# Hybrid state-space and attention block with a squared-ReLU MLP

A Trainium2 kernel in Tile, and a series of changes to it. Each change is traced through the code, then its result is given.

The kernel treats 2048 tokens as two halves of 1024, each passing through input projections, a chunked state-space scan, windowed attention, output projections and an MLP. Weights and activations are split into high and low float32r parts, and `mm3` forms each product with three matmuls. `Gemms` keeps a list of projection units whose matmuls fill gaps left by the scan and the attention, while the MLP uses seven block products per column block and `ff2` gathers them from PSUM into `s.acc`. `last_rows` sums the squares kept in `s.osq` and, when it is given `h`, in `s.sq`, turns them into a scale per token, and scales and stores `s.acc`. The scheduler derives semaphores and slot waits from the tile accesses, and most pools are opened and closed by hand so that later tiles reuse earlier memory.

## The inputs

The reference program's inputs, by name, type and shape:

~~~text
x: float32 [1, 2048, 1024]
norm_mix_w: float32 [1, 1024]
w_in: float32 [1, 1024, 4112]
rel_bias: float32 [1, 513, 8]
conv_w: float32 [1, 4, 1536]
conv_b: float32 [1, 1536]
dt_bias: float32 [1, 16]
a_log: float32 [1, 16]
d_skip: float32 [1, 16]
ssd_norm_w: float32 [1, 1024]
w_out: float32 [1, 1536, 1024]
norm_mlp_w: float32 [1, 1024]
w_ff1: float32 [1, 1024, 4096]
w_ff2: float32 [1, 4096, 1024]
norm_final_w: float32 [1024]
~~~

## The kernel

This version passes the check below. Parts that the changes do not touch are left out, as marked.

~~~python
from contextlib import ExitStack
import concourse.bass as bass
import concourse.tile as tile
from concourse import mybir
from concourse.masks import make_identity
from concourse._compat import with_exitstack
F = mybir.dt.float32
R = mybir.dt.float32r
AF = mybir.ActivationFunctionType
ALU = mybir.AluOpType
PSUM = bass.MemoryType.PSUM
DRAM = bass.MemoryType.DRAM
TC = dict(schedule_with_timeline_sim=True)
P = 128
D = 1024
T = 2048
TH = 1024
NKT = D // P
HEADS = 8
FF = 4096
EPS = 1e-5
C_MIX, C_MLP, C_FIN, C_SSD, C_CW, C_CB, C_DS, C_AL, C_DTB = 0, 8, 16, 24, 32, 80, 92, 100, 116
NPAR = 120
FILL_0, FILL_1, FILL_A, FILL_Y = 3000, 4800, 880, 2100
FIRST = 2000
XB = 2
DT1, DT1B, DT2 = 32000, 10000, 5000
SSD0 = 13000
AHEAD, SKIP = 3, 2
HEAD = ((0, 512), (512, 1024))
W1, SQ = 7, 4
PA = {"P1": "A11", "P2": "A12", "P3": "S4", "P4": "A22", "P5": "S1", "P6": "S2", "P7": "S3"}
PB = {"P1": "B11", "P2": "B21", "P3": "B22", "P4": "T4", "P5": "T1", "P6": "T2", "P7": "T3"}
ON = {"P2": "P1", "P3": "P5", "P4": "P7"}
BLK = ("A21", "A22", "A11", "A12")
SUMS = {"B11": 0, "B22": 1, "T1": 2, "T3": 3, "B21": 4, "T2": 5, "T4": 6}
# ... lines 37 to 40 left out
FREED = (4, 5, 0, 2, 3, 1, 7, 6)
class Gemms:
    def __init__(self, load, split):
        self.load_, self.split_ = load, split
        self.units, self.at, self.gen = [], 0, None
        self.raw, self.w = {}, {}
        self.limit, self.due, self.held = None, 0, []
        self.horizon = 0
    def add(self, src, fn):
        self.units.append((src, fn))
    def load(self, i):
        if i < self.horizon and i not in self.raw and self.units[i][0] is not None:
            self.raw[i] = self.load_(self.units[i][0])
    def split(self, i):
        if i < self.horizon and i not in self.w and self.units[i][0] is not None:
            self.load(i)
            self.w[i] = self.split_(self.raw[i])
# ... lines 58 to 74 left out
    def fill(self, ns):
        self.due += ns
        while self.due > 0 and self.at < self.limit:
            self.due -= self.step() or 0
        self.due = min(self.due, 0)
    def finish(self, n):
        self.due = 0
        while self.at < n:
            self.step()
    def hold(self):
        while self.step() is not None:
            pass
        self.held.append(self.gen)
        self.gen = None
        self.at += 1
    def weave(self, n):
        for i in range(self.at, self.at + n):
            self.split(i)
        self.load(self.at + n)
        self.load(self.at + n + 1)
        gens = [self.units[i][1](*self.w.get(i, ())) for i in range(self.at, self.at + n)]
        yield
        left = list(gens)
        while left:
            left = [gen for gen in left if next(gen, None) is not None]
            yield
        for i in range(n):
            self.split(self.at + n + i)
        self.held += gens
        self.at += n
    def release(self, order=None):
        for i in order or range(len(self.held)):
            for _ in self.held[i]:
                pass
        self.held = []
@with_exitstack
def hymba(ctx, tc, xT, win, wdt, wout, w1, w2, par, rel, out):
# ... lines 112 to 114 left out
    def open_pool(name, side="left", space=None):
        es = ExitStack()
        kw = dict(name=name, bufs=1, reuse_waits="tile")
        if space is not None:
            kw["space"] = space
        else:
            kw["side"] = side
        return es, es.enter_context(tc.tile_pool(**kw))
    def bsl(b, n=512):
        return slice(b * n, (b + 1) * n)
    const = ctx.enter_context(tc.tile_pool(name="const", bufs=1, side="right"))
    wp = ctx.enter_context(tc.tile_pool(name="wp", bufs=1, side="right"))
    wq = ctx.enter_context(tc.tile_pool(name="wq", bufs=1, side="left"))
    dt_pool = ctx.enter_context(tc.tile_pool(name="dtp", bufs=1, side="right"))
    dram = ctx.enter_context(tc.tile_pool(name="dram", bufs=1, space=DRAM))
    def stream(src=None, shape=(P, TH), name="strm"):
        t = wp.tile(list(shape), F, name=name, tag="strm", bufs=2)
        if src is not None:
            sp.dma_start(t, src)
        return t
    ident = const.tile([P, P], F, name="ident")
    make_identity(nc, ident)
    ones = const.tile([P, P], F, name="ones")
    pool.memset(ones, 1.0)
    tri = const.tile([P, P], F, name="tri")
# ... lines 140 to 142 left out
    pr = const.tile([P, NPAR], F, name="pr")
    hcw = const.tile([P, 60], F, name="hcw")
    nmlp = const.tile([P, 8], F, name="nmlp")
    nega = const.tile([P, 16], F, name="nega")
    halo = const.tile([P, 12, 3], F, name="halo")
    pool.memset(halo, 0.0)
    state = [const.tile([P, 512], F, name=f"state{g}") for g in range(2)]
    def w_tile(name):
        return wq.tile([P, 8, P], R, name=name, tag="w", bufs=8)
    def parts(t):
        return t[:, 0], t[:, 1]
    h_d = dram.tile([2, NKT, P, TH], F, name="h_d")
    y_d = dram.tile([2, 8, P, TH], F, name="y_d")
    a_d = dram.tile([2, 4, P, TH], F, name="a_d")
    x_d = dram.tile([NKT, P, TH], F, name="x_d")
    f_d = dram.tile([2, 4, 7, P, 4, 512], F, name="f_d")
    k_d = dram.tile([4, P, 2, 512], F, name="k_d")
    v_d = dram.tile([4, P, 4 * 256], F, name="v_d")
    cs_d = dram.tile([2, P, P], F, name="cs_d")
    def load_small():
        sp.dma_start(pr, par)
        act.activation(hcw, pr[:, C_CW:C_CW + 60], AF.Copy, scale=0.5)
        act.activation(nmlp, pr[:, C_MLP:C_MLP + 8], AF.Copy, scale=-1.0)
    def load_wd(s):
        wdtr = stream(wdt, (P, NKT, 16), "wdtr")
        wd = s.wd = dt_pool.tile([P, NKT, 48], R, name="wd")
        act.activation(wd[:, :, 0:16], wdtr, AF.Copy)
        act.activation(wd[:, :, 16:32], wdtr, AF.Copy, scale=0.0)
        dve.tensor_tensor(wd[:, :, 32:48], wdtr, wd[:, :, 0:16].bitcast(F), op=ALU.subtract)
    def split(hi, lo, raw):
        act.activation(hi, raw, AF.Copy)
        dve.tensor_tensor(lo, raw, hi.bitcast(F), op=ALU.subtract)
    def w_load(src):
        raw = wp.tile([P, 8, P], F, name="wraw", tag="wraw", bufs=2)
        sp.dma_start(raw, src)
        return raw
    def w_split(raw):
        hi, lo = w_tile("whi"), w_tile("wlo")
        split(hi, lo, raw)
        return hi, lo
    gm = Gemms(w_load, w_split)
    MM = 213
    def mm3(ps, terms, first=True, last=True, on=False):
        n = 3 * len(terms)
        i = 0
        for (wh, wl, xh, xl) in terms:
            for a, b in ((wh, xh), (wh, xl), (wl, xh)):
                pe.matmul(ps, a, b, start=(first and i == 0), stop=(last and i == n - 1),
                          skip_group_check=on)
                i += 1
            yield 3 * MM
    def rsqrt(v, r, t):
# ... lines 195 to 199 left out
        dve.tensor_tensor(r, r, t, op=ALU.mult)
    def split_scaled(src, w, hi, lo):
        act.activation(hi, src, AF.Copy, scale=w)
        dve.scalar_tensor_tensor(lo, src, w, hi.bitcast(F), op0=ALU.mult, op1=ALU.subtract)
# ... lines 204 to 207 left out
        def splits():
            for hi, lo in pairs:
                split(hi, lo, lo.bitcast(F))
                yield
        return pairs, splits()
    def x_tiles(s):
        return [s.xp.tile([P, 2, TH], R, name="x", tag="x", bufs=NKT) for _ in range(NKT)]
    def norm_rows(p_, ss, n, tp, q=None, scale=1.0 / D):
        sums = p_[:, 504:512] if p_.shape[1] == 512 else p_[:, 1016:1024]
        ss = ss if isinstance(ss, list) else [ss]
        for i, part in enumerate(ss):
            for t in range(n):
                pe.matmul(sums[:, t:t + 1], part[:, bsl(t, P)], ones[:, 0:1], start=(i == t == 0),
                          stop=(i == len(ss) - 1 and t == n - 1))
        v, r, t_, dg = tp(n)
        if q is None:
            dve.tensor_scalar(v, sums[:, 0:n], scale, EPS, op0=ALU.mult, op1=ALU.add)
        else:
            dve.tensor_tensor(v, sums[:, 0:n], q[0], op=ALU.mult)
            dve.tensor_scalar(v, v, scale, EPS, op0=ALU.mult, op1=ALU.add)
        act.activation(r, v, AF.Sqrt)
        dve.reciprocal(r, r)
        dve.tensor_tensor(t_, r, r, op=ALU.mult)
        dve.tensor_tensor(t_, t_, v, op=ALU.mult)
        dve.tensor_scalar(t_, t_, -0.5, 1.5, op0=ALU.mult, op1=ALU.add)
        if q is not None:
            dve.tensor_tensor(r, r, q[1], op=ALU.mult)
        dve.tensor_tensor(r, r, t_, op=ALU.mult)
        dve.tensor_tensor(dg, ident.unsqueeze(1).broadcast_to([P, n, P]),
                          r.unsqueeze(2).broadcast_to([P, n, P]), op=ALU.mult)
        yield
        dg = dg.rearrange("p a b -> p (a b)")
        for c in range(0, n * P, 512):
            w = min(512, n * P - c)
            pe.matmul(p_[:, c:c + w], ones, dg[:, c:c + w], start=True, stop=True)
        yield p_
    class H:
        pass
    hs = [H(), H()]
    def x_terms(s, wh, wl, c):
        return [(wh[:, kt, :], wl[:, kt, :], s.xh[kt][:, c], s.xl[kt][:, c]) for kt in range(NKT)]
    def cuts(s, ranges=((0, 512), (512, TH))):
        return [(c0 // 512, slice(c0 % 512, (c1 - 1) % 512 + 1), slice(c0, c1)) for c0, c1 in ranges]
    def in_proj(s, wh, wl, read, hold=None, ranges=((0, 512), (512, TH))):
        ps = {}
        wide = s.ps.tile([P, 2, 512], F, name="mw", tag="A", bufs=2) if hold == "A" else None
        for b, pc, c in cuts(s, ranges):
            if b not in ps:
                ps[b] = wide[:, b, :] if hold == "A" else s.ps.tile([P, 512], F, name="mm", tag="mm", bufs=2)
# ... lines 257 to 263 left out
    def u_dt(s):
        def fn():
            s.dtr = stream(None, (16, TH), "dtr")
            ps = {}
            for b, pc, c in cuts(s, s.head):
                if b not in ps:
                    ps[b] = s.ps.tile([P, 512], F, name="mm", tag="mm", bufs=2)
# ... lines 271 to 279 left out
    def u_conv(s, ci, keep):
        def fn(wh, wl):
            us = []
            def read(b, p_):
                if b == 0:
                    us.append(s.sa.tile([P, 1028], F, name="u", tag="u", bufs=2))
                    dve.tensor_copy(us[0][:, 0:3], halo[:, ci, :])
                act.activation(us[0][:, 3 + 512 * b:515 + 512 * b], p_, AF.Copy)
# ... lines 288 to 294 left out
            if ci < 8:
                o = s.sa.tile([P, TH], F, name="xs", tag="xs", bufs=8)
            else:
                o = s.sw.tile([P, TH], F, name="bc", tag="bc", bufs=4)
# ... lines 299 to 303 left out
            th = s.sa.tile([P, TH], F, name="th", tag="th", bufs=2)
# ... lines 305 to 308 left out
    def u_z(s, g, j):
        def fn(wh, wl):
            if g == 0:
                o = s.xs[0][j]
            elif j < 2:
                o = s.sw.tile([P, TH], F, name="sz", tag="bc", bufs=4)
            else:
                o = s.sa.tile([P, TH], F, name="sz", tag="xs", bufs=8)
            def read(b, p_):
                th = s.sw.tile([P, 512], F, name="zt", tag="yt", bufs=3)
# ... lines 319 to 330 left out
    def squares(s, g):
        xs = s.xs[g]
        s.yacc = s.sa.tile([P, 1028], F, name="yacc", tag="u", bufs=2)[:, :TH]
        act.activation(s.yacc, xs[0], AF.Square)
        for j in range(1, 4):
            sq = s.sa.tile([P, TH], F, name="ysq", tag="th", bufs=2)
            act.activation(sq, xs[j], AF.Square)
            dve.tensor_tensor(s.yacc, s.yacc, sq, op=ALU.add)
    def group_norm(s, g):
        xs = s.xs[g]
        r = s.sa.tile([P, 1028], F, name="yr", tag="u", bufs=2)[:, :TH]
        v = s.sw.tile([P, TH], F, name="rv", tag="rn", bufs=1)
        for b in range(2):
            p_ = s.ps.tile([P, 512], F, name="sB", tag="B", bufs=2)
            pe.matmul(p_, ones, s.yacc[:, bsl(b)], start=True, stop=True)
            dve.tensor_scalar(v[:, bsl(b)], p_, 1.0 / 512, EPS, op0=ALU.mult, op1=ALU.add)
        t = s.sa.tile([P, TH], F, name="rt", tag="th", bufs=2)
# ... lines 348 to 352 left out
    def u_group_norm(s, g):
        def fn():
            group_norm(s, g)
            yield 1800
        return fn
    def u_q(s, p):
        def fn(wh, wl):
            def read(b, p_):
                if b == 0:
                    s.qh[p] = [s.aw.tile([P, TH], R, name="qhh", tag="q", bufs=6) for _ in range(2)]
                    s.ql[p] = [s.aw.tile([P, TH], R, name="qll", tag="q", bufs=6) for _ in range(2)]
# ... lines 364 to 373 left out
    def u_k(s, p):
        def fn(wh, wl):
            def read(b, p_):
                if b == 0:
                    s.ks[p] = [s.kp.tile([P, 1536], R, name="ks", tag="ks", bufs=3) for _ in range(2)]
# ... lines 379 to 392 left out
    def u_v(s, p):
        def fn(wh, wl):
            vfs = []
            def read(b, p_):
                vf = s.al.tile([P, 512], F, name="vf", tag="vf", bufs=2)
                act.activation(vf, p_, AF.Copy)
                vfs.append(vf)
            yield from in_proj(s, wh, wl, read, "A" if p == 0 else None)
            vt = s.vt[p] = s.aw.tile([P, 12, 2, 2, 64], R, name="vt", tag="vt", bufs=2)
# ... lines 402 to 404 left out
            for b in range(2):
                vp = s.ps.tile([P, 512], F, name="sB", tag="B", bufs=2)
# ... lines 407 to 416 left out
    def u_wo_y(s, d):
        def fn(wh, wl):
            hx = stream(xT[d * P:(d + 1) * P, s.t0:s.t0 + TH])
            def terms(b, js):
                return [(wh[:, i, :], wl[:, i, :], s.ym[i][0][:, bsl(b)], s.ym[i][1][:, bsl(b)]) for i in js]
            ps = [s.ps.tile([P, 512], F, name="mm", tag="mm", bufs=2) for _ in range(2)]
# ... lines 423 to 435 left out
    def u_wo_a(s, dd):
        def fn(wh, wl):
            hs_, X = [], {n: (s.X[n][0][:, dd, :], s.X[n][1][:, dd, :]) for n in s.X}
            def tmp(name):
                return s.mp.tile([P, 512], F, name=name, tag="xt", bufs=5)
            def parts_of(n, src, w):
                split_scaled(src, w, *X[n])
            for z in range(2):
# ... lines 444 to 446 left out
                else:
                    hx = s.vp.tile([P, TH], F, name="hx", tag="h", bufs=2)
                    sp.dma_start(hx, h_d[s.hf, d])
                p_ = s.ps.tile([P, 2, 512], F, name="mf", tag="M", bufs=4)
# ... lines 451 to 480 left out
    def sum_a(n, o, v):
        a, b, op = {"S1": ("A21", "A22", ALU.add), "S2": ("S1", "A11", ALU.subtract),
                    "S3": ("A21", "A11", ALU.subtract), "S4": ("A12", "S2", ALU.subtract)}[n]
        o = {"S1": o, "S2": v.get("S1"), "S3": v.get("A21"), "S4": v.get("S2")}[n]
        dve.tensor_tensor(o, v[a], v[b], op=op)
        v[n] = o
    class Step1:
        def __init__(self, s, mp):
            self.s, self.mp, self.t, self.v = s, mp, {}, {}
        def load(self, i):
            raw = w_load(w1[self.mp, i]).rearrange("p (a b) c -> p a (b c)", a=2)
            self.v.update(zip((("A21", "A11"), ("A22", "A12"))[i], parts(raw)))
        def tile(self, n):
            self.t[n] = w_tile("w1").rearrange("p (a b) c -> p a (b c)", a=2)
        def split(self, n):
            if n[0] == "S":
                sum_a(n, self.s.vp.tile([P, 512], F, name="s1", tag="s1", bufs=1) if n == "S1" else None, self.v)
            if n not in self.t:
                self.tile(n)
            split(*parts(self.t[n]), self.v[n])
        def step(self, k):
            if k == 1:
                self.tile("S2")
            else:
                for n in {0: ("A11",), 2: ("S1", "S2"), 3: ("S3",), 4: ("A12",), 5: ("S4",), 6: ("A22",)}[k]:
                    self.split(n)
    def ff1(s, w, nw):
        for mp in range(16):
            nnw = Step1(s, mp + 2) if mp < 14 else None
            bank = {}
            def product(p, js):
                b = bank.get(ON.get(p, p))
                new = b is None
                if new:
                    b = bank[p] = s.ps.tile([P, 512], F, name="fb", tag="F", bufs=8)
                (wh, wl), (xh, xl) = parts(w.t[PA[p]]), s.X[PB[p]]
                for _ in mm3(b, [(wh[:, bsl(j, P)], wl[:, bsl(j, P)], xh[:, j, :], xl[:, j, :]) for j in js],
                             p not in ON and js[0] == 0, js[-1] == 3, p in ON):
                    pass
# ... lines 520 to 522 left out
            st = s.fw.tile([P, 8, 512], F, name="st", tag="st", bufs=2)
            a11, a22, t1, t3, a21, t2, t4, a12 = (st[:, i, :] for i in range(8))
            u = s.fw.tile([P, 512], F, name="u", tag="u", bufs=2)
            def square(o, x):
                act.activation(o, x, AF.Relu)
                act.activation(o, o, AF.Square)
# ... lines 529 to 559 left out
    def ff2(s):
        vs, ws, aa = [{} for _ in range(4)], {}, {}
        order = [(c, p) for c in range(4) for p in (ORD2F, ORD2, ORD2, ORD2L)[c]]
        def tile_w(c, n):
            i = (4 * c + BLK.index(n)) % 5
            vs[c][n] = s.f2.tile([P, 4, 512], F, name="w2", **(dict(tag="rb", bufs=2) if i < 2 else
                                                             dict(tag="ra", bufs=3)))
        def load_w(c, n, dps=slice(0, 4)):
            sp.dma_start(vs[c][n][:, dps, :], w2[c, BLK.index(n)][:, dps, :])
        def tile_s(c):
            vs[c]["S1"] = s.f2.tile([P, 4, 512], F, name="ws", tag="ws", bufs=1)
        def tile_wl(q):
            ws[q] = ([w_tile("w2h").rearrange("p (a b) c -> p a (b c)", a=2) for _ in range(2)],
                     s.f2.tile([P, 4, 512], R, name="wl", tag="wl", bufs=2))
# ... lines 574 to 587 left out
        def tile_a(q):
            aa[q] = [None, s.f2.tile([P, 4, 512], R, name="al", tag="al", bufs=3)]
        def load_a(q, js=slice(0, 4)):
            if q < len(order):
                c, p = order[q]
                if q:
                    tile_a(q)
                sp.dma_start(aa[q][1][:, js, :].bitcast(F), f_d[s.hf, c, SUMS[PB[p]]][:, js, :])
        def split_a(q):
            if q < len(order):
                if q:
                    aa[q][0] = s.f2.tile([P, 4, 512], R, name="ah", tag="ah", bufs=2)
                for js in (slice(0, 4),) if q else (slice(0, 2), slice(2, 4)):
                    hi, lo = (t[:, js, :] for t in aa[q])
                    split(hi, lo, lo.bitcast(F))
        def bank_of(c, p):
            if c == 0:
                return "N" if p == "P5" else "M"
            return "MN"[(c + ("P6", "P7" if c < 3 else "P1").count(p)) % 2]
        for n in ("A11", "A12", "A21", "A22"):
            tile_w(0, n)
        vs[0]["S1"] = s.f2.tile([P, 4, 512], F, name="ws", tag="ws", bufs=1)
        tile_a(0)
        aa[0][0] = s.f2.tile([P, 4, 512], R, name="ah", tag="ah", bufs=2)
        tile_wl(0)
        for h in (slice(0, 2), slice(2, 4)):
            load_w(0, "A11", h)
            load_a(0, h)
# ... lines 616 to 621 left out
        load_w(0, "A22")
        bank = {}
        for q, (c, p) in enumerate(order):
            k = q % 7
# ... lines 626 to 629 left out
            if c < 3:
                for n in ({0: BLK[:1], 5: BLK[1:2], 6: BLK[2:]} if c == 0 else
                          {0: BLK[:1], 3: BLK[1:2], 5: BLK[2:]}).get(k, ()):
                    tile_w(c + 1, n)
                    load_w(c + 1, n)
            ah, al = aa[q]
            def product(g, js, c=slice(0, 512)):
                if p not in ON and js[0] == 0 and c.start == 0:
                    bank[p, g] = s.ps.tile([P, 2, 512], F, name="mf", tag=bank_of(*order[q]), bufs=2)
                b = bank[ON.get(p, p), g]
                wh, wl = ws[q][0][g], ws[q][1][:, 2 * g:2 * g + 2, :]
                for z in range(2):
                    for _ in mm3(b[:, z, c], [(wh[:, z, bsl(j, P)], wl[:, z, bsl(j, P)], ah[:, j, c], al[:, j, c])
                                              for j in js], p not in ON and js[0] == 0, js[-1] == 3, p in ON):
                        pass
                return b
            if q == len(order) - 1:
                if s.hf == 0:
                    banks = [product(g, range(4)) for g in range(2)]
                    for g in range(2):
                        yield 3, 7, g
                        o = s.acc[:, 2 * g:2 * g + 2, 1, 0, :]
                        tc.keep_in_program_order(dve.tensor_tensor(o, banks[g], o, op=ALU.add))
                        last_squares(s, g, 1, 0)
                else:
                    s.sq = [stream(None, (P, 2, 512), "osq") for _ in range(2)]
                    for h in range(2):
                        cs = bsl(h, 256)
                        for g in range(2):
                            b = product(g, range(4), cs)
                            for z in range(2):
                                o = s.acc[:, 2 * g + z, 1, 0, cs]
                                dve.tensor_tensor(o, b[:, z, cs], o, op=ALU.add)
                                act.activation(s.sq[g][:, z, cs], o, AF.Square)
                            yield 3, 7 + h, g
                return
            for g in range(2):
                for js in (range(4),) if q else (range(2), range(2, 4)):
                    b = product(g, js)
                dps = slice(2 * g, 2 * g + 2)
                if p in ("P1", "P6"):
                    o = s.accu[:, dps, :]
                else:
                    m, n = {"P2": (0, 0), "P3": (0, 1), "P4": (1, 0), "P5": (1, 1), "P7": (1, 1)}[p]
                    o = s.acc[:, dps, m, n, :]
                if c == 0 and p not in ("P6", "P7"):
                    act.activation(o, b, AF.Copy)
                else:
                    dve.tensor_tensor(o, b, o, op=ALU.add)
                if c == 3 and p in ("P7", "P2"):
                    last_squares(s, g, m, n)
            if c == 3 and p == "P1":
                for m, n in ((1, 1), (0, 1), (1, 0)):
                    o = s.acc[:, :, m, n, :]
                    dve.tensor_tensor(o, o, s.accu, op=ALU.add)
                for g in range(2):
                    last_squares(s, g, 0, 1)
    def last_squares(s, g, m, n):
        if (n, m, g) not in s.osum:
            s.osum.append((n, m, g))
        first = len([x for x in s.osum if x[0] == n]) == 1
        o = s.acc[:, 2 * g:2 * g + 2, m, n, :]
        if first:
            act.activation(s.osq[n], o, AF.Square)
        else:
            sq = stream(None, (P, 2, 512), "osq")
            act.activation(sq, o, AF.Square)
            dve.tensor_tensor(s.osq[n], s.osq[n], sq, op=ALU.add)
    marks = {}
    def mark(hf, name):
        marks[hf, name] = len(gm.units)
    for hf in range(2):
        s = hs[hf]
        s.hf, s.t0 = hf, hf * TH
        s.head = HEAD if hf == 0 else ((0, 512), (512, TH))
        s.xs, s.B, s.C, s.sz = ([], []), [], [], []
# ... lines 706 to 731 left out
    def until(s, name):
        gm.finish(marks[s.hf, name])
    def dt_chain(s):
        def sm(tag, name):
            return dt_pool.tile([P, P], F, name=name, tag=tag, bufs=1)
        dtp = s.ps.tile([P, 512], F, name="sB", tag="B", bufs=2)
        for c in range(8):
            pe.transpose(dtp[:, c * 16:(c + 1) * 16], s.dtr[:, c * P:(c + 1) * P], ident[:16, :16])
        u_ = sm("d0", "dt_u")
        dve.tensor_copy(u_, dtp[:, :P])
        e_ = sm("d1", "dt_e")
        act.activation(e_, u_, AF.Abs)
        act.activation(e_, e_, AF.Exp, scale=-1.0)
        s_ = sm("d2", "dt_s")
        dve.tensor_scalar(s_, e_, 2.0, None, op0=ALU.add)
        dve.reciprocal(s_, s_)
        dve.tensor_tensor(s_, s_, e_, op=ALU.mult)
        s2 = sm("d3", "dt_s2")
        dve.tensor_tensor(s2, s_, s_, op=ALU.mult)
        dve.tensor_scalar(e_, s2, 2.0 / 17.0, 2.0 / 15.0, op0=ALU.mult, op1=ALU.add)
        for n in (13, 11, 9, 7, 5, 3, 1):
            dve.tensor_tensor(e_, e_, s2, op=ALU.mult)
            dve.tensor_scalar(e_, e_, 2.0 / n, None, op0=ALU.add)
        dve.tensor_tensor(e_, e_, s_, op=ALU.mult)
        s.dtt = sm("d4", "dtt")
        dve.scalar_tensor_tensor(s.dtt, u_, 0.0, e_, op0=ALU.max, op1=ALU.add)
        if s.hf == 0:
            tc.keep_in_program_order(act.activation(nega, pr[:, C_AL:C_AL + 16], AF.Exp))
            act.activation(nega, nega, AF.Copy, scale=-1.0)
        da = sm("d3", "at")
        dve.tensor_tensor(da.rearrange("p (c h) -> p c h", h=16), s.dtt.rearrange("p (c h) -> p c h", h=16),
                          nega.unsqueeze(1).broadcast_to([P, 8, 16]), op=ALU.mult)
        yield
        csp = s.ps.tile([P, 512], F, name="sB", tag="B", bufs=2)
        pe.matmul(csp[:, 0:P], tri, da, start=True, stop=True)
        pe.matmul(csp[:, P:2 * P], ones, da, start=True, stop=True)
        s.cst = sm("d0", "cst")
        dve.tensor_copy(s.cst, csp[:, 0:P])
        s.etot = sm("d1", "etot")
        act.activation(s.etot, csp[:, P:2 * P], AF.Exp)
        s.dec = sm("d2", "dec")
        dve.tensor_tensor(s.dec, csp[:, P:2 * P], s.cst, op=ALU.subtract)
        act.activation(s.dec, s.dec, AF.Exp)
        yield
        csT = s.ps.tile([P, 512], F, name="sB", tag="B", bufs=2)
        pe.transpose(csT[:, 0:P], s.cst, ident)
        csr = sm("d3", "csr")
        dve.tensor_copy(csr, csT[:, 0:P])
        sp.dma_start(cs_d[s.hf], csr)
        yield
    def ssd_a(s, g, c):
# ... lines 783 to 787 left out
        E = r.E = sw.tile([P, 8, P], F, name="csb", tag="csb", bufs=3)
        sp.dma_start(E, cs_d[hf, col, :].partition_broadcast(P))
        r.ecs = sw.tile([P, 4, P], F, name="ecs", tag="ecs", bufs=2)
# ... lines 791 to 797 left out
        tp = s.ps.tile([P, 512], F, name="sB", tag="B", bufs=2)
        for j in range(4):
            pe.transpose(tp[:, bsl(j, P)], xs[j][:, ch], ident)
        r.X = sw.tile([P, 8, 64], F, name="X", tag="X", bufs=2)
        dve.tensor_tensor(r.X, tp.rearrange("p (h d) -> p h d", d=64),
                          s.dtt[:, col].unsqueeze(2).broadcast_to([P, 8, 64]), op=ALU.mult)
        sB = s.ps.tile([P, 512], F, name="sB", tag="B", bufs=2)
        pe.transpose(sB[:, 0:P], Bf[:, ch], ident)
        pe.matmul(sB[:, P:2 * P], Bf[:, ch], Cf[:, ch], start=True, stop=True)
        cbm = sw.tile([P, P], F, name="cbm", tag="cbm", bufs=2)
        dve.tensor_tensor(cbm, sB[:, P:2 * P], tri, op=ALU.mult)
        r.Bt = sw.tile([P, P], F, name="Bt", tag="Bt", bufs=2)
# ... lines 810 to 812 left out
        r.Xd = sw.tile([P, 8, 64], F, name="Xd", tag="Xd", bufs=2)
        dve.tensor_tensor(r.Xd, r.X, s.dec[:, col].unsqueeze(2).broadcast_to([P, 8, 64]), op=ALU.mult)
        return r
    def ssd_b(s, g, c, r):
# ... lines 817 to 820 left out
        yp = s.ps.tile([P, 2, 512], F, name="yp", tag="A", bufs=2)
        yd = yp[:, 0, :].rearrange("p (j l) -> p j l", l=P)
        yo = yp[:, 1, :].rearrange("p (j l) -> p j l", l=P)
        t = s.sw.tile([P, 4, P], F, name="yt", tag="yt", bufs=3)
# ... lines 825 to 835 left out
        if not last:
            st = s.ps.tile([P, 512], F, name="sB", tag="B", bufs=2)
# ... lines 838 to 858 left out
    def att_s(s, p, hd, qg, i):
        if qg == 0 and i == 0:
            head = 2 * p + hd
            s.bias = s.al.tile([P, 640], F, name="bias", tag="bias", bufs=2)
# ... lines 863 to 870 left out
        S = s.ps.tile([P, 2, 512], F, name="S", tag="A", bufs=2)
# ... lines 872 to 875 left out
        pt = s.al.tile([P, 640], F, name="pt", tag="pt", bufs=2)
        mx = s.al.tile([P, 1], F, name="mx", tag="mx", bufs=4)
        sm = s.al.tile([P, 1], F, name="sum", tag="sum", bufs=4)
# ... lines 879 to 888 left out
    def att_t(s, i, r):
        pt, nk = r
        if i == 0:
            s.ph = s.kp.tile([P, 4, 5, P], R, name="ph", tag="ph", bufs=1)
            s.pl = s.kp.tile([P, 4, 5, P], R, name="pl", tag="pl", bufs=1)
        n = nk * P
        tp = s.ps.tile([P, 2, 512], F, name="tp", tag="A", bufs=2).rearrange("p a b -> p (a b)")
# ... lines 896 to 901 left out
    def att_v(s, p, hd, qg):
        pv = s.ps.tile([P, 512], F, name="sB", tag="B", bufs=2)
        order = [kb for kb in (4, 3, 5, 2, 6, 1, 7, 0) if kb >= (4 if s.hf == 0 and qg == 0 else 0)]
        z = 0
        for kb in order:
            i0, i1 = max(0, kb - 4), min(3, kb)
            lhsT = s.vt[p][:, 4 * qg + kb, hd, :, :].rearrange("p a d -> p (a d)")
            b0 = i0 * 4 + kb
            for t_ in (s.ph, s.pl):
                rhs = t_.rearrange("p i c k -> p (i c) k")[:, b0:b0 + 4 * (i1 - i0) + 1:4, :]
                pe.matmul(pv[:, i0 * P:(i1 + 1) * P], lhsT, rhs, start=(z == 0), stop=(z == 2 * len(order) - 1))
                z += 1
        vs = s.al.tile([64, 512], F, name="vs", tag="vf", bufs=2)
        act.activation(vs, pv[64:128, :], AF.Copy)
        dve.tensor_tensor(vs, pv[0:64, :], vs, op=ALU.add)
        sp.dma_start(a_d[s.hf, p, 64 * hd:64 * hd + 64, bsl(qg)], vs)
    def open_y(s):
        gm.limit = marks[s.hf, "woy"]
        s.ytiles = x_tiles(s)
        s.ym, s.ysplit = split_loads(lambda: s.ytiles.pop(0), [y_d[s.hf, i] for i in range(8)])
        for _ in range(AHEAD):
            next(s.ysplit)
    def attention(s):
# ... lines 925 to 927 left out
        def fill(ns):
            if s.skip:
                s.skip -= 1
                return
            gm.fill(ns)
            if gm.at >= marks[s.hf, "p3"] and s.ym is None:
                open_y(s)
                s.skip = SKIP
        s.ym, s.skip = None, 0
        for n, b in enumerate(blocks):
            nr = None
            if n + 1 < len(blocks):
                if blocks[n + 1][0] != b[0]:
                    until(s, f"p{b[0] + 1}")
# ... lines 942 to 954 left out
    def last_rows(s, n, p_, h=None):
        nt, t0 = (4, 0) if h is None else (2, 2 * h)
        cs = slice(t0 * P, (t0 + nt) * P)
        def tp(n):
            t = [s.fw.tile([P, 4], F, name="tn", tag="tn", bufs=6)[:, :n] for _ in range(3)]
            return *t, s.fw.tile([P, 4, P], F, name="dg", tag="dg", bufs=2)[:, :n]
        squares = [s.osq[n][:, z, cs] for z in range(2)]
        if h is not None:
            squares += [t[:, z, cs] for t in s.sq for z in range(2)]
        rows = norm_rows(p_, squares, nt, tp,
                         tuple(s.rc[:, i, 4 * n + t0:4 * n + t0 + nt] for i in range(2)))
        yield next(rows)
        r = next(rows)[:, 0:nt * P]
        if s.hf == 0:
            act.activation(s.accu[:, 2 * n, :], r, AF.Copy)
            r = s.accu[:, 2 * n, :]
        yield
        for d in range(NKT):
            o = s.acc[:, d // 2, d % 2, n, cs]
            op = dve.scalar_tensor_tensor(o, o, pr[:, C_FIN + d:C_FIN + d + 1], r, op0=ALU.mult, op1=ALU.mult)
            if s.hf == 0:
                tc.keep_in_program_order(op)
            sp.dma_start(out[d * P:(d + 1) * P, s.t0 + 512 * n + cs.start:s.t0 + 512 * n + cs.stop], o)
            yield
    def mixer(s):
        s.es_s1, s.sa = open_pool(f"ssda{s.hf}", "left")
        s.es_s2, s.sw = open_pool(f"ssdb{s.hf}", "right")
        gm.limit = marks[s.hf, "m0"]
        gm.release()
        if s.hf == 0:
            gm.fill(DT1)
        else:
            gm.fill(DT1B)
        for _ in s.chain:
            gm.fill(DT2)
        until(s, "m0")
        gm.limit = marks[s.hf, "m1"]
        ssd(s, 0, FILL_0)
        until(s, "m1")
        gm.limit = marks[s.hf, "z"]
        ssd(s, 1, FILL_1)
        until(s, "z")
        for j in range(4):
            o = s.xs[1][j]
            dve.scalar_tensor_tensor(o, s.sz[4 + j], 0.5, o, op0=ALU.mult, op1=ALU.mult)
        squares(s, 1)
        gm.hold()
        group_norm(s, 1)
        gm.hold()
        gm.hold()
        s.es_s2.close()
        s.es_s1.close()
        s.es_a2, s.kp = open_pool(f"attb{s.hf}", "left")
        s.es_a1, s.al = open_pool(f"atta{s.hf}", "right")
        s.es_a3, s.aw = open_pool(f"attc{s.hf}", "right")
        gm.limit = marks[s.hf, "p3"]
        gm.release((1, 2, 0))
        gm.fill(FIRST)
        attention(s)
        s.es_a3.close()
        s.es_a1.close()
        s.es_a2.close()
        s.es_v, s.vp = open_pool(f"vp{s.hf}", "right")
        s.es_m, s.mp = open_pool(f"am{s.hf}", "right")
        s.am, asplit = split_loads(lambda: s.mp.tile([P, 2, TH], R, name="am", tag="am", bufs=4),
                                   [a_d[s.hf, i] for i in range(4)])
        for _ in asplit:
            pass
        until(s, "woy")
        s.es_ps.close()
        s.es_x.close()
    def means(p_, v):
        for b in range(2):
            dve.tensor_scalar(v[:, bsl(b)], p_[b], 1.0 / D, EPS, op0=ALU.mult, op1=ALU.add)
    def sums_f(s, src):
        p_ = [s.ps.tile([P, 512], F, name="fb", tag="F", bufs=8) for _ in range(2)]
        for b in range(2):
            pe.matmul(p_[b], ones, src[:, bsl(b)], start=True, stop=True)
        return p_
    def mlp(s):
# ... lines 1035 to 1037 left out
        for p in ORD1:
            n = PB[p]
            s.X[n] = tuple(xx.tile([P, 4, 512], R, name=f"x{n}{i}") for i in "hl")
# ... lines 1041 to 1055 left out
        ra = s.fw.tile([P, TH], F, name="ra")
        n = hs[1]
        def squares_of(src, kt):
            hx = stream(src)
            act.activation(hx if kt else ra, hx, AF.Square)
            if kt:
                dve.tensor_tensor(ra, ra, hx, op=ALU.add)
        for mp in ff1(s, w, nw):
# ... lines 1064 to 1066 left out
            elif mp == 6:
                s.v = s.vp.tile([P, TH], F, name="v", tag="h", bufs=2)
                means(sums_f(s, ra), s.v)
                rsqrt(s.v, ra, stream(None, name="rt"))
                act.activation(ra, ra, AF.Square)
            elif mp == 7:
                p_ = s.ps.tile([P, 512], F, name="fb", tag="F", bufs=8)
                for t in range(8):
                    pe.matmul(p_[:, t:t + 1], ra[:, bsl(t, P)], ident[:, 0:1], start=True, stop=True)
                s.rc = const.tile([P, 2, 8], F, name="rc")
                dve.tensor_copy(s.rc[:, 1, :], p_[:, 0:8])
                dve.tensor_tensor(s.rc[:, 0, :], s.rc[:, 1, :], s.rc[:, 1, :], op=ALU.mult)
            elif s.hf == 0 and 8 <= mp < 12:
                for kt in (2 * mp - 16, 2 * mp - 15):
                    squares_of(xT[kt * P:(kt + 1) * P, TH:2 * TH], kt)
            elif s.hf == 0 and mp == 13:
                s.rx = s.vp.tile([P, TH], F, name="rx", tag="h", bufs=2)
                rv = stream(None, name="rv")
                means(sums_f(s, ra), rv)
                rsqrt(rv, s.rx, ra)
            elif mp == 15:
                s.es_xx.close()
                s.es_g, s.f2 = open_pool(f"f2{s.hf}", "left")
                products = ff2(s)
                next(products)
        s.es_f.close()
        s.es_ps.close()
        s.es_ps, s.ps = open_pool(f"psG{s.hf}", space=PSUM)
        s.es_f, s.fw = open_pool(f"fg{s.hf}", "right")
        s.acc = s.fw.tile([P, 4, 2, 2, 512], F, name="acc")
        s.accu = s.fw.tile([P, 4, 512], F, name="accu")
        s.osq = [s.accu[:, 2 * n:2 * n + 2, :] for n in range(2)]
        s.osum = []
        tail = lambda: s.ps.tile([P, 2, 512], F, name="mf", tag="M", bufs=2).rearrange("p a b -> p (a b)")
        rows = []
        for c, k, p in products:
            if s.hf == 0 and c == 0 and k > 2:
                for kt in (2 * k - 6, 2 * k - 5):
                    hx = stream(xT[kt * P:(kt + 1) * P, TH:2 * TH])
                    dve.scalar_tensor_tensor(hx, hx, pr[:, C_MIX + kt:C_MIX + kt + 1], s.rx,
                                             op0=ALU.mult, op1=ALU.mult)
                    sp.dma_start(x_d[kt], hx)
            if s.hf == 0 and (c, k) == (2, 2):
                load_wd(n)
            if s.hf == 0 and (c, k) == (3, 4):
                gm.horizon = len(gm.units)
                gm.load(gm.at + 1)
                gm.load(gm.at + 2)
            if s.hf == 0 and (c, k) == (3, 6):
                gm.split(gm.at + 1)
                gm.split(gm.at + 2)
            if s.hf == 0 and (k, p) == (7, 0):
                s.es_g.close()
                n.es_x, n.xp = open_pool("xp1", "left")
                xt = x_tiles(n)
                n.xh, n.xl = zip(*(parts(xt[i]) for i in FREED))
                for hi, lo, src in zip(n.xh, n.xl, (x_d[kt] for kt in range(NKT))):
                    sp.dma_start(lo.bitcast(F), src)
                left = list(zip(n.xh, n.xl))
            if s.hf == 0 and k == 7:
                for hi, lo in left[4 * p:4 + 2 * p]:
                    split(hi, lo, lo.bitcast(F))
            if s.hf == 1 and (c, k) == (3, 6):
                rows.append(last_rows(s, 1, tail()))
                next(rows[0])
            if s.hf == 1 and (c, k, p) == (3, 7, 0):
                for _ in rows[0]:
                    pass
            if s.hf == 1 and (c, k, p) == (3, 8, 0):
                rows.append(last_rows(s, 0, tail(), 0))
                next(rows[1])
            if c == 1 or (c, k) == (2, 0):
                d = 7 * (c - 1) + k
                hx = stream(h_d[s.hf, d])
                dve.tensor_tensor(hx, hx, s.v, op=ALU.mult)
                o = s.acc[:, d // 2, d % 2].rearrange("p a b -> p (a b)")
                dve.tensor_tensor(o, o, hx, op=ALU.add)
        if s.hf == 0:
            s.es_ps.close()
            for hi, lo in left[6:]:
                split(hi, lo, lo.bitcast(F))
            n.es_ps, n.ps = open_pool("psA1", space=PSUM)
            n.ps.tile([P, 2, 512], F, name="mw", tag="A", bufs=2)
            products = gm.weave(3)
            for _ in range(NKT + 1):
                next(products)
            rows = [last_rows(s, b, n.ps.tile([P, 512], F, name="sB", tag="B", bufs=2)) for b in (1, 0)]
            for r in rows:
                next(r)
            for _ in products:
                pass
            for r in rows:
                next(r)
            n.chain = dt_chain(n)
            next(n.chain)
            for r in rows:
                for _ in r:
                    pass
            s.es_f.close()
            s.es_v.close()
        else:
            rows.append(last_rows(s, 0, tail(), 1))
            for r in rows[1:]:
                next(r)
            for r in rows[1:]:
                for _ in r:
                    pass
            s.es_f.close()
            s.es_v.close()
            s.es_g.close()
            s.es_ps.close()
    s = hs[0]
    gm.horizon = marks[0, "woa"]
    s.es_x, s.xp = open_pool("xp0", "left")
    s.xh, s.xl = zip(*(parts(t) for t in x_tiles(s)))
    s.es_ps, s.ps = open_pool("psA0", space=PSUM)
    es_n, nw = open_pool("norm0", "right")
    xr = [nw.tile([P, TH], F, name=f"xr{kt}") for kt in range(NKT)]
    warm = nw.tile([P, 1], F, name="warm")
    act.activation(warm, ones[:, 0:1], AF.Sqrt)
    def x_load(c):
        for kt in range(NKT):
            sp.dma_start(xr[kt][:, c], xT[kt * P:(kt + 1) * P, c])
    def x_squares(c):
        w = c.stop - c.start
        ss = nw.tile([P, 512], F, name="ss", tag="ss", bufs=2)[:, :w]
        for kt in range(NKT):
            sq = nw.tile([P, 512], F, name="sq", tag="sq", bufs=SQ)[:, :w] if kt else ss
            act.activation(sq, xr[kt][:, c], AF.Square)
            if kt:
                add = dve.tensor_tensor(ss, ss, sq, op=ALU.add)
                if c.start:
                    tc.keep_in_program_order(add)
                yield ss
    def x_norm(c, ss, following, found):
        w = c.stop - c.start
        def tp(n):
            t = [nw.tile([P, n], F, name="tn", tag="tn", bufs=6) for _ in range(3)]
            return *t, nw.tile([P, n, P], F, name="dg", tag="dg", bufs=1)
        rows = norm_rows(s.ps.tile([P, 512], F, name="sB", tag="B", bufs=2), ss, w // P, tp)
        yield next(rows)
        r = next(rows)[:, :w]
        for kt in range(NKT):
            xb = nw.tile([P, 512], F, name="xb", tag="xb", bufs=XB)[:, :w]
# ... lines 1211 to 1242 left out
def _layout(inp):
# ... lines 1244 to 1275 left out
    a["rel"] = c(np.tile(rel[idx].T, (1, 129)))
    return a
_INS = ["xT", "win", "wdt", "wout", "w1", "w2", "par", "rel"]
def kernel(**inputs):
# ... lines 1280 to 1285 left out
    for n in _INS:
        arrays[f"in_{n}"] = a[n]
        args.append(nc.dram_tensor(f"in_{n}", a[n].shape, mybir.dt.from_np(a[n].dtype), kind="ExternalInput").ap())
    args.append(nc.dram_tensor("out_0", (D, T), F, kind="ExternalOutput").ap())
# ... lines 1290 to 1294 left out
~~~

## The check

Each version is built for the chip and then run in the instruction-level simulator with its race detector on. The run must end, and the outputs must be finite and agree with the reference within bounds. A version can fail by a data race (a PSUM bank conflict among them), a semaphore race, a deadlock, NaN or inf, wrong values, a read of memory that it has not written, or a refusal by the build. The simulator fills memory that was never written with NaN and refuses most reads of bytes that still belong to an earlier tile. Tile gives a tile its slot at its first write; tiles of one tag take their slots in the order in which the code first writes them, while other ready work may be reordered; a deadlock over slots is found when the kernel is built.

## Change 1, to the kernel above

~~~diff
--- before.py
+++ after.py
@@ -646,10 +646,10 @@
             if q == len(order) - 1:
                 if s.hf == 0:
                     banks = [product(g, range(4)) for g in range(2)]
+                    yield 3, 7, p
                     for g in range(2):
-                        yield 3, 7, g
                         o = s.acc[:, 2 * g:2 * g + 2, 1, 0, :]
-                        tc.keep_in_program_order(dve.tensor_tensor(o, banks[g], o, op=ALU.add))
+                        dve.tensor_tensor(o, banks[g], o, op=ALU.add)
                         last_squares(s, g, 1, 0)
                 else:
                     s.sq = [stream(None, (P, 2, 512), "osq") for _ in range(2)]
@@ -1115,16 +1115,14 @@
             if s.hf == 0 and (c, k) == (3, 6):
                 gm.split(gm.at + 1)
                 gm.split(gm.at + 2)
-            if s.hf == 0 and (k, p) == (7, 0):
+            if s.hf == 0 and k == 7:
                 s.es_g.close()
                 n.es_x, n.xp = open_pool("xp1", "left")
                 xt = x_tiles(n)
                 n.xh, n.xl = zip(*(parts(xt[i]) for i in FREED))
                 for hi, lo, src in zip(n.xh, n.xl, (x_d[kt] for kt in range(NKT))):
                     sp.dma_start(lo.bitcast(F), src)
-                left = list(zip(n.xh, n.xl))
-            if s.hf == 0 and k == 7:
-                for hi, lo in left[4 * p:4 + 2 * p]:
+                for hi, lo in zip(n.xh, n.xl):
                     split(hi, lo, lo.bitcast(F))
             if s.hf == 1 and (c, k) == (3, 6):
                 rows.append(last_rows(s, 1, tail()))
@@ -1143,14 +1141,11 @@
                 dve.tensor_tensor(o, o, hx, op=ALU.add)
         if s.hf == 0:
             s.es_ps.close()
-            for hi, lo in left[6:]:
-                split(hi, lo, lo.bitcast(F))
             n.es_ps, n.ps = open_pool("psA1", space=PSUM)
-            n.ps.tile([P, 2, 512], F, name="mw", tag="A", bufs=2)
+            rows = [last_rows(s, b, n.ps.tile([P, 512], F, name="sB", tag="B", bufs=2)) for b in (1, 0)]
             products = gm.weave(3)
             for _ in range(NKT + 1):
                 next(products)
-            rows = [last_rows(s, b, n.ps.tile([P, 512], F, name="sB", tag="B", bufs=2)) for b in (1, 0)]
             for r in rows:
                 next(r)
             for _ in products:
~~~

In the first half, the last product yields once before both sums, unpinned from program order; all `x` splits move to that yield, and the `sB` row tiles replace the placeholder `mw` tile. Two things are to be checked: whether both `banks` are read by their sums before `psA1` tiles reuse that PSUM, and whether every `sB` and `A` tile in `psA1` gets its slot without a circular wait.

The generator issues both `product(g, range(4))` calls, yields `3, 7, p`, and when resumed writes both sums from `banks[g]` before it returns. Only after the loop over `products` ends does `s.es_ps.close()` run and `psA1` open. By the Trainium skill's page "PSUM — Partial Sum Buffer" there are eight 2 KiB banks; tags M and N, two slots of two banks each, fill them all. A new tile's first write on the banks of those sums therefore waits for the recorded sums. The lost pin fixed only a position: each sum still depends on its matmuls and on `o`, and reads nothing in the closed `f2` pool.

Tag B has `bufs=2`. The row tiles, though created earlier, take slots at their first `next(r)`. Their last reader is `act.activation(s.accu[:, 2 * n, :], r, AF.Copy)`, which needs only that row's own chain; two `dg` and six `tn` slots cover both rows. `dtp`, the third B tile, follows both copies.

The old placeholder was never written, so it held no slot. Of the three woven units `u_dt` uses the two `mm` slots, leaving at most two `wide` tiles for two A slots. No wait closes a circle.

Verdict: it passes the check.

Result: the version passed the check.

## Change 2, on top of change 1

~~~diff
--- before.py
+++ after.py
@@ -1151,12 +1151,10 @@
             for _ in products:
                 pass
             for r in rows:
-                next(r)
+                for _ in r:
+                    pass
             n.chain = dt_chain(n)
             next(n.chain)
-            for r in rows:
-                for _ in r:
-                    pass
             s.es_f.close()
             s.es_v.close()
         else:
~~~

Each `last_rows` generator of the first half is now run to its end before `dt_chain(n)` is created and first advanced. Two things are to be checked: whether each copy into `s.accu[:, 2 * n, :]` comes after the last read of the `s.osq` squares it overwrites, and whether both `sB` slots held by the rows are released before `dt_chain` first writes its own `sB` tile.

Both generators have already taken their first step, in which `norm_rows` issues two parts times four, eight, sum matmuls per row. `s.osq[n]` is `s.accu[:, 2 * n:2 * n + 2, :]`, so row 1 reads slices 2 and 3, and row 0 reads slices 0 and 1. A copy writes slice `2 * n`, which only its own row reads. The copied value comes from `ones` times `dg`, `dg` from `r`, `r` from `v`, and `v` from the finished sums. All eight reads thus precede the copy by data dependence.

Tag B has two slots, one per row. After the copy `r` is rebound to `s.accu[:, 2 * n, :]`, so the eight pinned scalings read SBUF and the copy is the bank's last reader. Row 0's vector work up to `dg` was issued in its first step, so row 1's scalings do not stand in its way.

`next(n.chain)` then writes `dtp`, the third B tile, and stops before `csp`. It waits for row 1's copy, which needs only `dg` and `tn` tiles already held. The bank is released and the chain goes on.

Verdict: it passes the check.

Result: the version passed the check.

## Change 3, on top of change 2

~~~diff
--- before.py
+++ after.py
@@ -1151,18 +1151,17 @@
             for _ in products:
                 pass
             for r in rows:
+                next(r)
+            n.chain = dt_chain(n)
+            next(n.chain)
+            for r in rows:
                 for _ in r:
                     pass
-            n.chain = dt_chain(n)
-            next(n.chain)
             s.es_f.close()
             s.es_v.close()
         else:
-            rows.append(last_rows(s, 0, tail(), 1))
-            for r in rows[1:]:
-                next(r)
-            for r in rows[1:]:
-                for _ in r:
+            for b in (1, 0):
+                for _ in last_rows(s, b, tail()):
                     pass
             s.es_f.close()
             s.es_v.close()
~~~

The first half again starts `dt_chain(n)` between the rows' second step and their drain, and the second half ends by running `last_rows(s, b, tail())` for b = 1 and 0. Two things are to be checked: whether every block of `s.acc` in the second half is scaled and stored exactly once, and whether the sums for n = 0 include the squares held in `s.sq`.

In the second half `rows.append(last_rows(s, 1, tail()))` runs at `(3, 6)`, and at `(3, 7, 0)` the loop `for _ in rows[0]` drains it. Its eight scalings overwrite `s.acc[:, d // 2, d % 2, 1, :]` in place, and eight stores follow. The new loop begins with b = 1 and builds that generator again. The copy into `s.accu` is guarded by `s.hf == 0`, so `s.osq[1]` still holds its squares and the same `r` results. The block, already scaled, is multiplied by its weight and `r` a second time and stored over columns 1536 to 2047.

For n = 0, the last product squares the m = 1 block into `s.sq`, and `last_rows` adds those tiles only under `if h is not None`. The call `last_rows(s, b, tail())` passes no `h`, so its sums cover 512 of 1024 channels. The generator begun at `(3, 8, 0)` is left after one step, before any scaling.

This is a second fault, in columns 1024 to 1535. The output is wrong.

Verdict: it gives wrong values.

Result: the version gave wrong values.

~~~text
output 0 (1, 2048, 1024): relative error 3.909e-01 (under 2e-2 is asked for); farthest at (0, 1643, 165): 1.4896959066390991 for 4.707918643951416
~~~

## Change 4, on top of change 2

~~~diff
--- before.py
+++ after.py
@@ -154,7 +154,6 @@
     h_d = dram.tile([2, NKT, P, TH], F, name="h_d")
     y_d = dram.tile([2, 8, P, TH], F, name="y_d")
     a_d = dram.tile([2, 4, P, TH], F, name="a_d")
-    x_d = dram.tile([NKT, P, TH], F, name="x_d")
     f_d = dram.tile([2, 4, 7, P, 4, 512], F, name="f_d")
     k_d = dram.tile([4, P, 2, 512], F, name="k_d")
     v_d = dram.tile([4, P, 4 * 256], F, name="v_d")
@@ -676,7 +675,7 @@
                     act.activation(o, b, AF.Copy)
                 else:
                     dve.tensor_tensor(o, b, o, op=ALU.add)
-                if c == 3 and p in ("P7", "P2"):
+                if c == 3 and p in ("P7", "P2", "P4"):
                     last_squares(s, g, m, n)
             if c == 3 and p == "P1":
                 for m, n in ((1, 1), (0, 1), (1, 0)):
@@ -952,29 +951,18 @@
             r = nr
         gm.fill(2000)
         att_v(s, *group)
-    def last_rows(s, n, p_, h=None):
-        nt, t0 = (4, 0) if h is None else (2, 2 * h)
-        cs = slice(t0 * P, (t0 + nt) * P)
+    def last_rows(s, n, p_):
         def tp(n):
-            t = [s.fw.tile([P, 4], F, name="tn", tag="tn", bufs=6)[:, :n] for _ in range(3)]
-            return *t, s.fw.tile([P, 4, P], F, name="dg", tag="dg", bufs=2)[:, :n]
-        squares = [s.osq[n][:, z, cs] for z in range(2)]
-        if h is not None:
-            squares += [t[:, z, cs] for t in s.sq for z in range(2)]
-        rows = norm_rows(p_, squares, nt, tp,
-                         tuple(s.rc[:, i, 4 * n + t0:4 * n + t0 + nt] for i in range(2)))
+            t = [s.fw.tile([P, n], F, name="tn", tag="tn", bufs=6) for _ in range(3)]
+            return *t, s.fw.tile([P, n, P], F, name="dg", tag="dg", bufs=2)
+        rows = norm_rows(p_, [s.osq[n][:, z, :] for z in range(2)], 4, tp,
+                         (s.rc[:, 0, 4 * n:4 * n + 4], s.rc[:, 1, 4 * n:4 * n + 4]))
         yield next(rows)
-        r = next(rows)[:, 0:nt * P]
-        if s.hf == 0:
-            act.activation(s.accu[:, 2 * n, :], r, AF.Copy)
-            r = s.accu[:, 2 * n, :]
-        yield
+        r = next(rows)[:, 0:512]
         for d in range(NKT):
-            o = s.acc[:, d // 2, d % 2, n, cs]
-            op = dve.scalar_tensor_tensor(o, o, pr[:, C_FIN + d:C_FIN + d + 1], r, op0=ALU.mult, op1=ALU.mult)
-            if s.hf == 0:
-                tc.keep_in_program_order(op)
-            sp.dma_start(out[d * P:(d + 1) * P, s.t0 + 512 * n + cs.start:s.t0 + 512 * n + cs.stop], o)
+            o = s.acc[:, d // 2, d % 2, n, :]
+            dve.scalar_tensor_tensor(o, o, pr[:, C_FIN + d:C_FIN + d + 1], r, op0=ALU.mult, op1=ALU.mult)
+            sp.dma_start(out[d * P:(d + 1) * P, s.t0 + 512 * n:s.t0 + 512 * n + 512], o)
             yield
     def mixer(s):
         s.es_s1, s.sa = open_pool(f"ssda{s.hf}", "left")
@@ -1098,41 +1086,12 @@
         s.osq = [s.accu[:, 2 * n:2 * n + 2, :] for n in range(2)]
         s.osum = []
         tail = lambda: s.ps.tile([P, 2, 512], F, name="mf", tag="M", bufs=2).rearrange("p a b -> p (a b)")
-        rows = []
         for c, k, p in products:
-            if s.hf == 0 and c == 0 and k > 2:
-                for kt in (2 * k - 6, 2 * k - 5):
-                    hx = stream(xT[kt * P:(kt + 1) * P, TH:2 * TH])
-                    dve.scalar_tensor_tensor(hx, hx, pr[:, C_MIX + kt:C_MIX + kt + 1], s.rx,
-                                             op0=ALU.mult, op1=ALU.mult)
-                    sp.dma_start(x_d[kt], hx)
             if s.hf == 0 and (c, k) == (2, 2):
                 load_wd(n)
-            if s.hf == 0 and (c, k) == (3, 4):
+            if s.hf == 0 and (c, k) == (3, 6):
                 gm.horizon = len(gm.units)
-                gm.load(gm.at + 1)
-                gm.load(gm.at + 2)
-            if s.hf == 0 and (c, k) == (3, 6):
                 gm.split(gm.at + 1)
-                gm.split(gm.at + 2)
-            if s.hf == 0 and k == 7:
-                s.es_g.close()
-                n.es_x, n.xp = open_pool("xp1", "left")
-                xt = x_tiles(n)
-                n.xh, n.xl = zip(*(parts(xt[i]) for i in FREED))
-                for hi, lo, src in zip(n.xh, n.xl, (x_d[kt] for kt in range(NKT))):
-                    sp.dma_start(lo.bitcast(F), src)
-                for hi, lo in zip(n.xh, n.xl):
-                    split(hi, lo, lo.bitcast(F))
-            if s.hf == 1 and (c, k) == (3, 6):
-                rows.append(last_rows(s, 1, tail()))
-                next(rows[0])
-            if s.hf == 1 and (c, k, p) == (3, 7, 0):
-                for _ in rows[0]:
-                    pass
-            if s.hf == 1 and (c, k, p) == (3, 8, 0):
-                rows.append(last_rows(s, 0, tail(), 0))
-                next(rows[1])
             if c == 1 or (c, k) == (2, 0):
                 d = 7 * (c - 1) + k
                 hx = stream(h_d[s.hf, d])
@@ -1140,8 +1099,17 @@
                 o = s.acc[:, d // 2, d % 2].rearrange("p a b -> p (a b)")
                 dve.tensor_tensor(o, o, hx, op=ALU.add)
         if s.hf == 0:
+            s.es_g.close()
             s.es_ps.close()
+            n.es_x, n.xp = open_pool("xp1", "left")
             n.es_ps, n.ps = open_pool("psA1", space=PSUM)
+            xt = x_tiles(n)
+            n.xh, n.xl = zip(*(parts(xt[i]) for i in FREED))
+            for kt in range(NKT):
+                src = xT[kt * P:(kt + 1) * P, TH:2 * TH]
+                xr = w_load(src.rearrange("p (a b) -> p a b", b=P)).rearrange("p a b -> p (a b)") if kt % 2 else stream(src)
+                dve.tensor_tensor(xr, xr, s.rx, op=ALU.mult)
+                split_scaled(xr, pr[:, C_MIX + kt:C_MIX + kt + 1], n.xh[kt], n.xl[kt])
             rows = [last_rows(s, b, n.ps.tile([P, 512], F, name="sB", tag="B", bufs=2)) for b in (1, 0)]
             products = gm.weave(3)
             for _ in range(NKT + 1):
@@ -1158,11 +1126,8 @@
             s.es_f.close()
             s.es_v.close()
         else:
-            rows.append(last_rows(s, 0, tail(), 1))
-            for r in rows[1:]:
-                next(r)
-            for r in rows[1:]:
-                for _ in r:
+            for b in (1, 0):
+                for _ in last_rows(s, b, tail()):
                     pass
             s.es_f.close()
             s.es_v.close()
~~~

It drops `x_d` and the half-row tail, normalizes the next half's `x` after the products, lets `last_rows` scale straight from PSUM, and adds "P4" to the `last_squares` condition. Two things are to be checked: whether `s.osq[0]` holds the squares of all its `acc` blocks in both halves, and whether each `sB` bank keeps its row until the last scaling has read it.

In the first half the last product's branch calls `last_squares(s, g, 1, 0)` for both g, which adds the m = 1 squares to those that "P2" left in `s.osq[0]`. In the second half that branch takes its `else`: `act.activation(s.sq[g][:, z, cs], o, AF.Square)` writes the squares to `s.sq`, and `return` follows. The tuple with "P4" stands below that `return`. The map gives "P4" the block (1, 0), the very block the last branch adds to, so at c == 3 it never reaches the tuple. The diff also deletes `squares += [t[:, z, cs] for t in s.sq for z in range(2)]`, the only reader of `s.sq`.

Each `sB` bank is read by eight scalings, and `for _ in r` issues both rows' scalings before `dt_chain` writes `dtp`. With two B slots, `dtp` waits for the reads of the bank it takes, so the rows stay intact.

The second half's `s.osq[0]` therefore holds d = 0, 2, 4 and 6 alone, 512 of 1024 channels, while `scale` is still `1.0 / D`. Columns 1024 to 1535 are scaled from a mean square that lacks half its terms, and come out wrong.

Verdict: it gives wrong values.

Result: the version gave wrong values.

~~~text
output 0 (1, 2048, 1024): relative error 2.084e-01 (under 2e-2 is asked for); farthest at (0, 1461, 668): 7.208798885345459 for 4.8986735343933105
~~~
